# A change to a kernel

A Trainium2 kernel in raw Bass. Each change is traced through the code before it is run; then its result is given, and at the end why.

## The inputs

From the reference program:

~~~python
D_MODEL = 1024
BATCH = 1
SEQ = 512
DEPTH = 1
CHUNK = 64
MIX_WIDTH = D_MODEL
ATTN_WIDTH = MIX_WIDTH // 2
N_HEADS = 8
HEAD_DIM = ATTN_WIDTH // N_HEADS
POOL_WIDTH = MIX_WIDTH - ATTN_WIDTH
POOL_WINDOWS = (2, 4, 8, 16)
N_POOL_GROUPS = len(POOL_WINDOWS)
POOL_GROUP = POOL_WIDTH // N_POOL_GROUPS
IN_WIDTH = 3 * ATTN_WIDTH + N_HEADS + POOL_WIDTH
D_FF = -(-(8 * D_MODEL) // (3 * 256)) * 256
Q_BLOCK = 128
EPS = 1e-6
DEPTH_2 = 2
ROPE_THETA = 500000.0
NORM_EPS = 1e-6
N_MIXERS = 2
DA_HEADS = 8
DA_HEAD_DIM = D_MODEL // (2 * DA_HEADS)
DA_ROT = DA_HEAD_DIM // 4
MLA_HEADS = 16
MLA_Q_RANK = 384
MLA_KV_RANK = 256
MLA_NOPE = 64
MLA_ROPE = 32
MLA_V = 64
FFN_HIDDEN = 2816
CONV_WIDTH = 3
N_DA_LAYERS = (DEPTH_2 + N_MIXERS - 1) // N_MIXERS
N_MLA_LAYERS = DEPTH_2 // N_MIXERS
_drawn_inputs = setup_inputs
def setup_inputs(seed=0):
    out = dict(first_inputs(seed))
    for name, value in second_inputs(seed + 1).items():
        if name != "x":
            out[name + "_2"] = value
    return out
def setup_inputs(seed=0):
    import zlib
    import numpy as np
    out = dict(_drawn_inputs(seed))
    spreads = {}
    factors = {'attn_norm_g_2': 4.182,
     'ffn_norm_g_2': 6.633,
     'da_lam_q1_2': 8.0,
     'da_subln_g_2': 7.915,
     'mla_q_norm_g_2': 21.463,
     'mla_kv_norm_g_2': 23.728,
     'ffn_conv_b_2': 6.418,
     'final_norm_g_2': 32.286}
    for name, (base, spread) in spreads.items():
        noise = np.random.default_rng([zlib.crc32(name.encode()), seed]).standard_normal(out[name].shape)
        drawn = base * np.exp(spread * noise) if base else spread * noise
        out[name] = __import__('jax').numpy.asarray(drawn.astype(out[name].dtype))
    for name, factor in factors.items():
        out[name] = (out[name] * factor).astype(out[name].dtype)
    return out
~~~

## The kernel

This version passes the check below. Parts that the changes do not touch are left out, as marked.

~~~python
from contextlib import ExitStack
import concourse.bass as bass
from concourse import mybir
P = 128
S = 512
D = 1024
SLOT = 1024
FW = 528
EPS = 1e-6
PARTS = (range(0, 4), range(4, 8), range(8, 11))
BIG = float(2.0 ** 100)
F32 = mybir.dt.float32
# ... lines 13 to 16 left out
C_ID, C_MA, C_MC, C_IH, C_ONE = 0, 128, 256, 384, 576
# ... lines 18 to 27 left out
NT, NFS, NB, NRAW, NSP = 36, 9, 8, 2, 3
STN = 8
WAIT = "wait"
SIGNALS = {
    "load": {}, "tri_load": {}, "bf_load": {}, "lam_load": {}, "fin_load": {}, "out_store": {},
    "whi": {"act": 1}, "wlo": {"dve": 1}, "hi": {"act": 1}, "lo": {"dve": 1},
    "gemm_f": {"pe": 1}, "gemm_t": {"pe": 1}, "mix": {"pe": 1}, "add": {"dve": 1},
    "warm": {"pe": 1}, "x_turn": {"pe": 1}, "x_copy_a": {"act": 1}, "x_copy_v": {"dve": 1},
    "vec": {"pe": 1, "act": 1}, "cvec": {"pe": 1, "act": 1}, "consts": {"act": 1}, "blank": {"pool": 1},
# ... lines 37 to 43 stand in the diff
    "value_two": {"pe": 1}, "o_rest": {"dve": 1}, "o_both": {"dve": 1},
    "z_inverse": {"dve": 1}, "o_low": {"act": 1}, "o_sum": {"dve": 1}, "z_wide": {"pool": 1}, "spread": {"pe": 1},
    "o_sq": {"act": 1}, "o_copy": {"act": 1}, "o_scale": {"dve": 1},
    "gate_in": {"dve": 2}, "gate_exp": {"act": 2}, "gate_log": {"dve": 2}, "gate_zero": {"pool": 1}, "gate_sum": {"pe": 1},
    "gate_rows": {"dve": 2},
# ... lines 49 to 55 stand in the diff
class Step:
    def __init__(self, kind, fields):
        self.kind = kind
        for name, value in fields.items():
            object.__setattr__(self, name, value)
class Group:
    done = turned = two = False
    gated = True
    heads = 8
class Slot:
    def __init__(self, i):
        self.i, self.free, self.ready = i, [], []
class Ring:
    def __init__(self, n):
        self.fr = [Slot(i) for i in range(n)]
    def get(self):
        s = self.fr.pop(0)
        s.ready = []
        return s
    def put(self, s, *done):
        s.free = list(done)
        self.fr.append(s)
# ... lines 78 to 80 left out
    def wait_ge(self, sem, count):
        if self.past.get(id(sem), 0) < count:
            self.past[id(sem)] = count
            self.e.wait_ge(sem, count)
def counts(items):
    out = []
    for x in items:
        if isinstance(x, list):
            out += counts(x)
        elif x is not None:
            out.append(x)
    return out
LAG = {"pe": 100.0, "act": 40.0, "dve": 40.0, "pool": 120.0}
# ... lines 94 to 100 left out
def takes(kind, eng, f):
    def mm(n):
        return max(110.0, n / 2.26)
    def act(n, cols=0):
        return 170.0 + 93.0 * cols + 0.83 * n
    def dve(n):
        return 150.0 + 1.04 * n
# ... lines 108 to 113 stand in the diff
            return 3 * len(f["xs"]) * mm(f["width"])
        if kind == "mix":
            return 3 * mm(512)
# ... lines 117 to 129 left out
    if eng == "act":
        if kind in ("hi", "square"):
            return act(width_of(f["src"]), 0 if isinstance(f["scale"], float) else 1)
        if kind == "exp":
            return act(width_of(f["src"]), 1) + 290
        if kind == "tok_lat":
# ... lines 136 to 142 stand in the diff
        if kind == "lo":
            n = width_of(f["src"])
            return dve(n) if f["scale"] is None else 1.45 * dve(n) if f["from_x"] else 1.1 * dve(n)
# ... lines 146 to 150 left out
            return 190.0 + 220 + 240 + 1.0 * width_of(f["p1"])
        if kind == "wlo":
# ... lines 153 to 159 stand in the diff
def build(nc, a, out):
    with ExitStack() as ctx:
# ... lines 162 to 165 left out
        XT = sb("XT", [P, 8, S], F32)
        RAW = sb("RAW", [P, NRAW, SLOT], F32)
        WH = sb("WH", [P, NSP, SLOT], F32R)
        WL = sb("WL", [P, NSP, SLOT], F32R)
        R = sb("R", [P, NT, S], F32R)
        KT = sb("KT", [P, 16, S], F32R)
        PT = sb("PT", [P, 2, 20 * P], F32R)
        FS = sb("FS", [P, NFS, FW], F32)
        TOKS = [sb(f"TOK{n}", [P, 4, 676], F32) for n in range(2)]
        TOK = TOKS[0]
        RC = sb("RC", [P, 448], F32R)
        CN = sb("CN", [P, C_END], F32)
        VEC = sb("VEC", [P, V_END], F32)
        SM = sb("SM", [P, 672], F32)
        BK = [ctx.enter_context(nc.psum_tensor(f"bk{i}", [P, S], F32)) for i in range(NB)]
        on = {f"{kind}_{eng}": sem(f"{kind}_{eng}") for kind, engs in SIGNALS.items() for eng in engs}
# ... lines 182 to 186 left out
        s_kpe = sem("s_kpe")
        IDN, ONES = CN[:, C_ID:C_ID + P], CN[:, C_ONE:C_ONE + P]
        MASK_C, MASK_H, UPPER, LOWER = RC[:, 0:P], RC[:, P:2 * P], RC[:, 320:448], RC[:, 256:384]
# ... lines 190 to 192 left out
        def emit(kind, **fields):
            for eng, n in SIGNALS[kind].items():
                name = f"{kind}_{eng}"
                fields[eng + "0"] = made.get(name, 0)
                made[name] = fields[eng + "0"] + n
                newest[eng] = fields[eng] = (on[name], made[name])
            steps.append(Step(kind, fields))
            return steps[-1]
        strands, ready_at, free_at, tiled = [], {}, dict.fromkeys(LAG, 0.0), [False]
        def at_time(done):
            return ready_at.get((id(done[0]), done[1]), 0.0)
        def begins(eng, after):
            return max([free_at[eng]] + [at_time(d) + LAG[eng] for d in after])
        def emit(kind, **fields):
            t = None
            for eng, n in SIGNALS[kind].items():
                name = f"{kind}_{eng}"
                fields[eng + "0"] = made.get(name, 0)
                made[name] = fields[eng + "0"] + n
                newest[eng] = fields[eng] = (on[name], made[name])
                if n:
                    t = max(t or 0.0, begins(eng, fields.get("after", ())))
                    t += takes(kind, eng, fields)
                    if eng == "pe" and (kind == "pair") != tiled[0]:
                        t += 195.0
                        tiled[0] = kind == "pair"
                    ready_at[id(on[name]), made[name]] = t
                    free_at[eng] = t - HIDDEN[eng]
            st = Step(kind, fields)
            steps.append(st)
            return st
        def step(kind, **fields):
            return kind, fields
# ... lines 226 to 234 left out
        def spawn(gen, rank=1):
            serial[0] += 1
            strands.append(Strand(gen, (rank, serial[0])))
            return strands[-1]
# ... lines 239 to 271 left out
        def bank(use="one"):
            while not banks.fr or taken[use] >= cap[use]:
                yield None
            taken[use] += 1
            b = banks.get()
            b.use = use
            return b
        def put_bank(b, *done):
            taken[b.use] -= 1
            banks.put(b, *done)
# ... lines 282 to 291 left out
        def fill(pair, n=0):
# ... lines 293 to 310 left out
        def halves(dst_h, dst_l, src, after, scale=None, free=(), from_x=False):
            hi = yield step("hi", dst=dst_h, src=src, scale=1.0 if scale is None else scale, after=counts([*after, *free]))
            lo = yield step("lo", dst=dst_l, src=src, high=dst_h, scale=scale, from_x=from_x, after=[hi.act])
            return lo.dve
        def split_pair(pair, src, after, scale=None, rows=slice(0, P), from_x=False):
# ... lines 316 to 319 left out
        chunks = []
        def chunk(nk, width, *pieces):
            chunks.append((nk, width, pieces))
        def wap(w, r0, nk, c0, cw):
            return w[r0:r0 + nk * P, c0:c0 + cw].rearrange("(t p) c -> p t c", p=P)
# ... lines 325 to 327 left out
        m_in, uq, ukv, m_o = a["mla_w_in_2"][0], a["mla_w_uq_2"][0], a["mla_w_ukv_2"][0], a["mla_w_o_2"][0]
# ... lines 329 to 348 left out
        def plan_ffn(part, pieces, down, kept=False):
# ... lines 350 to 368 left out
        for part in range(len(PARTS)):
# ... lines 370 to 373 left out
        for g in (0, 1, 2):
            plan_rows(da_o, g * 256, 2)
# ... lines 376 to 389 stand in the diff
            plan_rows(m_o, g * 256, 2)
        plan_last_rows(m_o, 768)
        for part in range(len(PARTS)):
            plan_ffn(part, ((up2[1], 0), (up2[1], 2816)), dn2[1], part == len(PARTS) - 1)
        landed, lands, w_split, w_low, w_used = [], {}, {}, {}, {}
        kept = len(chunks) - 2 * len(PARTS[-1])
        def home(n):
            m, j = chunks[n][0] * chunks[n][1], n - kept
            if j < 0:
                return WH[:, n % NSP, 0:m], WL[:, n % NSP, 0:m]
# ... lines 400 to 405 stand in the diff
            landed.append(raw_cnt[n % NRAW])
        at, wires = [0], [0.0]
        def coming(n, t):
            nk, width, _ = chunks[n]
# ... lines 410 to 427 left out
        def weights():
            n = at[0]
            at[0] += 1
            while n not in w_low:
                yield None
            return n, chunks[n][0], w_low[n].dve
        def newest_use():
            return w_used[at[0] - 1]
        def gemm_f(X, nk_total, nm, evict, m0=0):
# ... lines 437 to 452 left out
        def gemm_t(X, nk_total, width, evict):
            bk, k = [None] * 4, 0
            while k < nk_total:
                n, nk, split = yield from weights()
                xs = [X[k + j] for j in range(nk)]
                while any(x.ready is None for x in xs):
                    yield None
                for t in range(4):
                    if bk[t] is None:
                        bk[t] = yield from bank("gemm")
                    st = yield step("gemm_t", n=n, t=t, bank=bk[t].i, o=0, width=width, xs=[(x.h.i, x.l.i) for x in xs], start=k == 0,
                                    stop=k + nk == nk_total, after=counts([split, *[x.ready for x in xs], *(bk[t].free if k == 0 else [])]))
                    if t == 3:
                        w_used[n] = st.pe
                    if k + nk == nk_total:
                        spawn(evict(t, bk[t], st.pe))
                k += nk
        def root(x, n, inv_d, after):
            v = small(n)
            st = yield step("root_in", x=x, v=v, inv_d=inv_d, after=counts(after))
            return (yield from root_of(v, n, st.dve))
# ... lines 474 to 606 left out
        kfree = [[] for _ in range(16)]
        kready = [None] * 16
# ... lines 609 to 615 left out
        ready_at[id(s_raw[0]), landed[0]], ready_at[id(s_raw[1]), landed[1]] = 5700.0, 6400.0
# ... lines 617 to 677 left out
        def turn_heads(tok, c0, width, n, after, ups, put):
            b = yield from bank()
            st = yield step("heads", bank=b.i, tok=tok, c0=c0 + n * width, width=width, after=counts([b.free, after]))
            ups.append(st.pe)
            done = yield from put(n, BK[b.i], st.pe)
            put_bank(b, *done)
        def q_tiles(rows, Q):
            def put(n, bank, done):
                lo = yield from split_pair(Q[n], bank[0:rows, :], [done], rows=slice(0, rows))
                return [lo]
            return put
        def k_pair(base):
            def put(n, bank, done):
                i = base + 4 * n
                lo = yield from halves(KT[:, i, :], KT[:, i + 1, :], bank[:, :], [done], None, [kfree[i + x] for x in range(4)])
# ... lines 693 to 707 stand in the diff
            heads = [(n, c) for n in range(len(pairs)) for c in ((0, 1) if gated else (0,))]
            order = [(n, spec) for n in range(len(pairs)) for spec in bundles]
# ... lines 710 to 984 left out
        def evict_v(G, t, src, done, r, view):
            while G.V[t // 2].h is None:
                yield None
            h, l = G.V[t // 2].h, G.V[t // 2].l
            if G.two:
                own = (h, l)[t % 2]
                sides = R[:, own.i, :].rearrange("p (h x c) -> p h x c", x=2, c=64)
                dh, dl, free = sides[:, :, 0, :], sides[:, :, 1, :], own.free
                src = src if view else src.rearrange("p (h c) -> p h c", c=64)
            else:
                o, free = (t % 2) * 256, h.free + l.free
                dh, dl = R[:, h.i, o:o + 256], R[:, l.i, o:o + 256]
                if view:
                    dh, dl = (d.rearrange("p (h c) -> p h c", c=64) for d in (dh, dl))
            lo = yield from halves(dh, dl, src, [done], r[:, t:t + 1], free)
            G.vr.append(lo)
            if len(G.vr) == 4:
                G.vready = G.vr
            return lo
        def new_group(G, nq):
            G.kbase = 8 * (kset[0] % 2)
# ... lines 1006 to 1014 left out
        def qkv_group(G, g, N, kind, spent, prior=None, before=None):
# ... lines 1016 to 1062 left out
            def turn_k(n):
                while before and not before.valued:
                    yield None
                yield from turn_heads(g % 2, 256, P, n, G.cut, G.ups, k_pair(G.kbase))
                G.split += 1
                G.turned = G.split == 4
# ... lines 1069 to 1074 left out
            def ev_v(t, bk, done):
                while N.rooted is None:
                    yield None
                res = []
                if extra:
                    st = yield step("tok_f", dst=G.flog[:, t * 8:t * 8 + 8], src=BK[bk.i][:, 256:264], r=N.r[:, t:t + 1],
                                    after=counts([done, N.rooted]))
                    res.append(st.act)
                    G.tflog.append(st.act)
                lo = yield from evict_v(G, t, BK[bk.i][:, 0:256], done, N.r, False)
                put_bank(bk, lo, *res)
# ... lines 1086 to 1242 left out
        Gs = [Group() for _ in range(4)]
        for G in Gs:
# ... lines 1245 to 1252 left out
        def lam_sums():
# ... lines 1254 to 1260 left out
            st = yield step("lam", ls=ls, subg=subg, after=[st.act])
            for G in Gs:
# ... lines 1263 to 1269 stand in the diff
            G.two = True
        def ev_lat(NM, c0, width):
            def ev(t, bk, done):
                while NM.rooted is None or len(Gs[2].ups) < 4:
                    yield None
                st = yield step("tok_lat", t=t, c0=c0, width=width, bank=bk.i, r=NM.r[:, t:t + 1],
                                after=counts([done, Gs[2].ups, NM.rooted]))
                lat.toks.append(st.act)
# ... lines 1278 to 1294 stand in the diff
            free = counts([jk.free, lat.toks[n - 4:n]])
            for t in range(4):
                st = yield step("lat_sq", dst=FS[:, jk.i, 0:width], src=TOK[:, t, c0:c0 + width], z=ssq[:, o + t:o + t + 1],
                                after=free)
                free = [st.act]
            fsl.put(jk, st.act)
# ... lines 1301 to 1362 stand in the diff
                if g < 2:
                    st = yield step("mask_query", tok=tok, after=G.tq)
                    lat.masked[tok] = st.pool
# ... lines 1366 to 1369 left out
                t1, t2 = (FS[:, s.i, o:o + 256].rearrange("p (t h c) -> p t h c", t=4, c=16) for o in (0, 256))
                st = yield step("rope", v1=v[:, :, :, 64:80], v2=v[:, :, :, 80:96], cs=cs, sn=sn, t1=t1, t2=t2,
# ... lines 1372 to 1395 stand in the diff
            if g == 3:
                for pair in CX:
                    drop(pair, newest_use())
        fgg = small(8)
        def products():
# ... lines 1401 to 1431 left out
            for g in range(4):
                prior, before = (Gs[g - 1] if g else A1), (Gs[g - 2] if g > 1 else None)
# ... lines 1434 to 1446 left out
            NM = last.n
            cap["gemm"], cap["one"] = 5, 4
            for f in range(5):
# ... lines 1450 to 1457 stand in the diff
                yield from mla_group(Ms[g], g, Ms[g - 1] if g else None, Ms[g - 2] if g > 1 else None)
            for g in (1, 2):
                yield from till(Ms[g])
# ... lines 1461 to 1467 left out
        def way_out(O):
# ... lines 1469 to 1473 left out
            for ts, pieces in (((0, 1), whole), ((2,), whole), ((3,), parted)):
# ... lines 1475 to 1486 left out
                for j, piece in order:
                    if len(ws) == j:
                        ws.append((yield from weights()))
                    n, nk, split = ws[j]
                    xs = O[2 * (j // 2):2 * (j // 2) + 2]
                    while any(x.ready is None for x in xs):
                        yield None
                    for t in ts:
# ... lines 1495 to 1498 left out
                        w_used[n] = b.full = st.pe
                for t in ts:
# ... lines 1501 to 1507 stand in the diff
            b = yield from bank()
            st = yield step("out_turn", t=t, c=c, bank=b.i, after=counts([b.free, *x_done[4 * c:4 * c + 4]]))
# ... lines 1510 to 1512 left out
        def block_out(t, pieces, bs, xs, gb):
            z, v = small(len(pieces)), [small(1) for _ in pieces]
            for n, ((c, o, width), b) in enumerate(zip(pieces, bs)):
# ... lines 1516 to 1522 left out
                if n == 0:
                    part = yield step("root_in", x=z[:, 0:1], v=v[0], inv_d=1.0 / D, after=[sq.act])
                    gained = yield step("out_gain", dst=x.dst, g=FS[:, gb[0].i, 0:S], after=[sq.act, (s_fin, 32)])
                else:
                    part = yield step("out_in", v=v[n], z=z[:, n:n + 1], w=v[n - 1], after=[sq.act, part.dve])
            r, rooted = yield from root_of(v[-1], 1, part.dve)
# ... lines 1529 to 1600 left out
        def tensor_program(e):
            w = Engine(e)
            def three(dst, lh, ll, rh, rl, start, stop):
                e.matmul(dst, lh, rh, start=start, stop=False)
                e.matmul(dst, lh, rl, start=False, stop=False)
                return e.matmul(dst, ll, rh, start=False, stop=stop)
            def turn(dst, src, ident=IDN):
                return e.transpose(dst, src, ident)
            for st in steps:
# ... lines 1610 to 1612 left out
                if k == "gemm_f":
                    for done in st.after:
                        w.wait_ge(*done)
                    nk, width, _ = chunks[st.n]
                    m, top = st.m * P, len(st.xs) - 1
                    wh, wl = (x.rearrange("p (t c) -> p t c", c=width) for x in home(st.n))
                    for j, (xh, xl) in enumerate(st.xs):
                        mm = three(BK[st.bank][:, :], wh[:, j, m:m + P], wl[:, j, m:m + P], R[:, xh, :], R[:, xl, :],
                                   st.start and j == 0, st.stop and j == top)
                    mm.then_inc(on["gemm_f_pe"], 1)
                elif k == "gemm_t":
                    for done in st.after:
                        w.wait_ge(*done)
                    nk, width, _ = chunks[st.n]
                    t, top = slice(st.t * P, st.t * P + P), len(st.xs) - 1
                    wh, wl = (x.rearrange("p (t c) -> p t c", c=width) for x in home(st.n))
                    dst, cs = BK[st.bank][:, 0:st.width], slice(st.o, st.o + st.width)
                    for j, (xh, xl) in enumerate(st.xs):
                        e.matmul(dst, R[:, xh, t], wh[:, j, cs], start=st.start and j == 0, stop=False)
# ... lines 1632 to 1637 stand in the diff
                    wh, wl = (x[:, st.n % NSP, st.m * P:st.m * P + P] for x in (WH, WL))
                    three(BK[st.bank][:, :], wh, wl, R[:, st.x[0], :], R[:, st.x[1], :], True, True).then_inc(on["mix_pe"], 1)
                elif k == "warm":
                    for done in st.after:
                        w.wait_ge(*done)
                    e.matmul(BK[st.bank][:, :], R[:, st.i, 0:P], R[:, st.i, :], start=True, stop=True).then_inc(on["warm_pe"], 1)
                elif k == "x_turn":
                    for done in st.after:
                        w.wait_ge(*done)
                    for t in range(4):
                        mm = turn(BK[st.bank][:, t * P:t * P + P], st.src[t])
                    mm.then_inc(on["x_turn_pe"], 1)
# ... lines 1650 to 1653 left out
                elif k == "cvec":
# ... lines 1655 to 1657 left out
                    for n in range(4):
                        mm = turn(BK[st.bank][:, 88 * n:88 * n + 88], st.src[:, n * P:n * P + P], CN[0:88, C_ID:C_ID + 88])
# ... lines 1660 to 1735 left out
                elif k == "value_two":
                    for done in st.after:
                        w.wait_ge(*done)
                    for j, (v, o) in enumerate(st.vs):
                        g0, n = (5 * (3 - j) if st.odd else 6 * j + 1) * P, (4 - j) * P
                        e.matmul(BK[st.bank][:, j * P:S], R[:, v, o:o + P], PT[:, 0, g0:g0 + n], start=j == 0, stop=False)
                        mm = e.matmul(BK[st.bank][:, j * P:S], R[:, v, o:o + P], PT[:, 1, g0:g0 + n], start=False, stop=j == 3)
                    mm.then_inc(on["value_two_pe"], 1)
                elif k == "gate_sum":
# ... lines 1745 to 1747 left out
                    for n in range(4):
                        mm = e.matmul(BK[st.bank][:, n * P:S], st.lf[:, n * P:n * P + P], st.tri[:, 0:S - n * P],
                                      start=n == 0, stop=n == 3)
                    mm.then_inc(on["gate_sum_pe"], 1)
                elif k == "out_turn":
                    for done in st.after:
                        w.wait_ge(*done)
                    for f in range(4):
                        mm = turn(BK[st.bank][:, f * P:f * P + P], XT[:, 4 * st.c + f, st.t * P:st.t * P + P])
                    mm.then_inc(on["out_turn_pe"], 1)
        def vector_program(e):
# ... lines 1759 to 1761 left out
            for st in steps:
                k = st.kind
# ... lines 1764 to 1773 stand in the diff
                    high = st.high.bitcast(F32)
                    if st.scale is None:
                        e.tensor_tensor(st.dst, st.src, high, ALU.subtract).then_inc(on["lo_dve"], 1)
                    else:
                        times_add(st.dst, st.src, st.scale, high, ALU.mult, ALU.subtract).then_inc(on["lo_dve"], 1)
                elif k == "add":
                    for done in st.after:
                        w.wait_ge(*done)
                    e.tensor_tensor(XT[:, st.m, :], BK[st.bank][:, :], XT[:, st.m, :], ALU.add).then_inc(on["add_dve"], 1)
# ... lines 1783 to 1909 left out
                elif k == "settle":
                    for done in st.after:
                        w.wait_ge(*done)
                    times_add(XT[:, st.f, :], XT[:, st.f, :], col(V_FG + st.f), st.bc, ALU.mult, ALU.mult).then_inc(on["settle_dve"], 1)
# ... lines 1914 to 1920 left out
                elif k == "lam":
                    for done in st.after:
                        w.wait_ge(*done)
                    e.tensor_tensor(st.ls[:, 2:3], st.ls[:, 1:2], st.ls[:, 0:1], ALU.subtract).then_inc(on["lam_dve"], 1)
                    w.wait_ge(on["lam_dve"], st.dve0 + 1)
# ... lines 1926 to 1935 stand in the diff
                    e.tensor_scalar(st.dst, st.src, float(96 ** -0.5), None, ALU.mult).then_inc(on["q_root_dve"], 1)
                    w.wait_ge(*st.dve)
                elif k == "out_in":
                    for done in st.after:
                        w.wait_ge(*done)
                    times_add(st.v, st.z, 1.0 / D, st.w, ALU.mult, ALU.add).then_inc(on["out_in_dve"], 1)
                elif k == "out_gain":
                    for done in st.after:
                        w.wait_ge(*done)
                    e.tensor_tensor(st.dst, st.dst, st.g, ALU.mult).then_inc(on["out_gain_dve"], 1)
                elif k == "out_add":
                    for done in st.after:
                        w.wait_ge(*done)
                    e.tensor_tensor(st.dst, st.src, st.dst, ALU.add).then_inc(on["out_add_dve"], 1)
                elif k == "out_scale":
                    for done in st.after:
                        w.wait_ge(*done)
                    times_add(st.dst, st.dst, st.r, st.g, ALU.mult, ALU.mult).then_inc(on["out_scale_dve"], 1)
        def scalar_program(e):
# ... lines 1955 to 1961 left out
            for at_step, st in enumerate(steps):
                k = st.kind
                if k == "whi":
                    nk, width, _ = chunks[st.n]
                    r, m = st.n % NRAW, nk * width
# ... lines 1967 to 1973 stand in the diff
                    e.activation(st.dst, st.src, ACT.Copy, scale=st.scale).then_inc(on["hi_act"], 1)
                elif k == "x_copy_a":
                    for done in st.after:
                        w.wait_ge(*done)
                    e.activation(XT[:, st.f, :], BK[st.bank][:, :], ACT.Copy).then_inc(on["x_copy_a_act"], 1)
                elif k == "vec":
                    w.wait_ge(*st.pe)
                    e.activation(VEC[:, st.lo:st.hi], BK[st.bank][:, st.lo:st.hi], ACT.Copy).then_inc(on["vec_act"], 1)
                    w.wait_ge(*st.act)
                elif k == "cvec":
                    w.wait_ge(*st.pe)
                    e.activation(VEC[:, V_CV:V_END], BK[st.bank][:, 0:352], ACT.Copy).then_inc(on["cvec_act"], 1)
# ... lines 1986 to 2008 left out
                elif k == "out_root":
                    for done in st.after:
                        w.wait_ge(*done)
                    e.activation(st.dst, st.dst, ACT.Copy, scale=st.r).then_inc(on["out_root_act"], 1)
                elif k == "over_copy":
                    for done in st.after:
                        w.wait_ge(*done)
                    e.activation(st.dst, BK[st.bank][:, :], ACT.Copy).then_inc(on["over_copy_act"], 1)
                elif k == "tok_qk":
# ... lines 2018 to 2020 left out
                    e.activation(TOKS[st.tok][:, st.t, 256:512], BK[st.bank][:, 256:512], ACT.Copy, scale=st.rk).then_inc(on["tok_qk_act"], 1)
                elif k == "tok_q":
                    for done in st.after:
                        w.wait_ge(*done)
# ... lines 2025 to 2035 stand in the diff
                    dst = TOK[:, st.t, st.c0:st.c0 + st.width]
                    e.activation(dst, BK[st.bank][:, 0:st.width], ACT.Copy, scale=st.r).then_inc(on["tok_lat_act"], 1)
                elif k == "tok_f":
                    for done in st.after:
                        w.wait_ge(*done)
                    e.activation(st.dst, st.src, ACT.Copy, scale=st.r).then_inc(on["tok_f_act"], 1)
                elif k == "key_row":
# ... lines 2043 to 2045 left out
                    e.activation(st.dst, st.src, ACT.Copy, scale=sel).then_inc(on["key_row_act"], 1)
                elif k == "exp":
                    for done in st.after:
                        w.wait_ge(*done)
                    e.activation(st.dst, st.src, ACT.Exp, scale=1.0, bias=st.bias, accum_out=st.z).then_inc(on["exp_act"], 1)
# ... lines 2051 to 2203 left out
~~~

## The check

Each version is built for the chip and then run in the instruction-level simulator with its race detector on. The run must end, and the outputs must be finite and agree with the reference within bounds. A version can fail by a data race, a semaphore race, a deadlock, NaN or inf, wrong values, a read of memory that it has not written, or a refusal by the build. The simulator fills memory that was never written with NaN and refuses most reads of bytes that still belong to an earlier tile.

## Change 1, to the kernel above

~~~diff
--- before.py
+++ after.py
@@ -37,7 +37,7 @@
     "square": {"act": 1}, "acc": {"pool": 1}, "sums": {"pe": 1}, "root_in": {"dve": 1}, "root_ez": {"dve": 1}, "root_exp": {"act": 2}, "root_out": {"dve": 3},
     "eighth": {"dve": 1}, "both_in": {"dve": 2}, "both_out": {"dve": 2},
     "over": {"pe": 1}, "over_copy": {"act": 1},
-    "tok_qk": {"act": 1}, "tok_q": {"act": 1}, "tok_k": {"act": 1}, "tok_lat": {"act": 1}, "tok_f": {"act": 1},
+    "tok_qk": {"act": 1}, "tok_q": {"act": 1}, "kv_scale": {"dve": 1}, "kv_f": {"pe": 1}, "kv_t": {"pe": 1}, "tok_lat": {"act": 1}, "tok_f": {"act": 1},
     "rope": {"pool": 3}, "heads": {"pe": 1},
     "key_row": {"act": 1}, "score": {"pe": 1}, "pair": {"pe": 1}, "max": {"dve": 1}, "exp": {"act": 1},
     "p_one": {"dve": 2}, "p_two": {"dve": 3}, "z_sq": {"dve": 1}, "turn": {"pe": 1}, "value": {"pe": 1},
@@ -49,7 +49,7 @@
     "scaled": {"dve": 1}, "silu": {"act": 1}, "tap2": {"act": 1}, "tap1": {"dve": 1}, "tap0": {"dve": 1},
     "prod": {"dve": 1}, "u_zero": {"pool": 1}, "window": {"pool": 1}, "ramp": {"pool": 1}, "less": {"dve": 1},
     "fg_cols": {"dve": 1}, "settle": {"dve": 1}, "lam_in": {"dve": 1}, "lam_exp": {"act": 1}, "lam": {"dve": 3},
-    "lat_sq": {"act": 1}, "kv_mean": {"dve": 1}, "q_root": {"dve": 1}, "kpe_copy": {}, "mask_key": {"pool": 1}, "mask_query": {"pool": 1},
+    "lat_sq": {"act": 1}, "q_root": {"dve": 1}, "kpe_copy": {}, "mask_key": {"pool": 1}, "mask_query": {"pool": 1},
     "out_turn": {"pe": 1}, "out_copy": {"act": 1}, "out_add": {"dve": 1}, "out_sq": {"act": 1}, "out_in": {"dve": 1},
     "out_gain": {"dve": 1}, "out_root": {"act": 1}, "out_scale": {"dve": 1},
 }
@@ -108,6 +108,10 @@
     if eng == "pe":
         if kind == "gemm_f":
             return 3 * len(f["xs"]) * mm(512)
+        if kind == "kv_f":
+            return 6 * mm(512)
+        if kind == "kv_t":
+            return 12 * mm(256)
         if kind == "warm":
             return 430.0
         if kind == "gemm_t":
@@ -136,7 +140,7 @@
             return act(f["width"], 1)
         if kind == "whi":
             return 210.0 + 0.83 * f["m"]
-        return {"tap2": 805.0, "silu": 625.0, "tok_qk": 890.0, "tok_q": 584.0, "tok_k": 482.0, "o_copy": 683.0,
+        return {"tap2": 805.0, "silu": 625.0, "tok_qk": 890.0, "tok_q": 584.0, "o_copy": 683.0,
                 "key_row": 710.0, "root_exp": 450.0, "lat_sq": 660.0, "consts": 510.0, "vec": 220.0, "cvec": 470.0, "tok_f": 270.0,
                 "gate_exp": 500.0, "lam_exp": 210.0}.get(kind, 600.0)
     if eng == "dve":
@@ -153,7 +157,7 @@
             return 175.0 + 1.07 * f["m"]
         return {"add": 682.0, "tap1": 743.0, "tap0": 743.0, "settle": 745.0, "root_in": 165.0, "root_ez": 165.0,
                 "root_out": 570.0, "both_in": 370.0, "both_out": 370.0, "eighth": 170.0, "lam_in": 500.0, "lam": 500.0,
-                "gate_in": 400.0, "gate_log": 560.0, "gate_rows": 1450.0, "out_in": 160.0, "z_sq": 160.0, "kv_mean": 170.0, "z_inverse": 160.0, "q_root": 170.0, "fg_cols": 160.0}.get(kind, 690.0)
+                "gate_in": 400.0, "gate_log": 560.0, "gate_rows": 1450.0, "out_in": 160.0, "z_sq": 160.0, "kv_scale": 1230.0, "z_inverse": 160.0, "q_root": 170.0, "fg_cols": 160.0}.get(kind, 690.0)
     if kind == "rope":
         return 5000.0 if width_of(f["v1"]) == 256 else 2100.0
     return {"acc": 1675.0, "window": 1250.0, "ramp": 220.0, "z_wide": 1300.0}.get(kind, 120.0)
@@ -376,14 +380,21 @@
         plan_last_rows(da_o, 768)
         for part in range(len(PARTS)):
             plan_ffn(part, ((up2[0], 0), (up2[0], 2816)), dn2[0])
+        for k, n in ((0, 3), (3, 3), (6, 2)):
+            chunk(n, 288, (0, wap(m_in, k * P, n, 384, 288)))
         for k in range(0, 8, 2):
             chunk(2, 384, (0, wap(m_in, k * P, 2, 0, 384)))
-        for k, n in ((0, 3), (3, 3), (6, 2)):
-            chunk(n, 288, (0, wap(m_in, k * P, n, 384, 288)))
+        keyed = set()
+        def plan_kv(g):
+            keyed.add(len(chunks))
+            chunk(2, 512, (0, wap(ukv, 0, 2, g * 512, 512)))
         for g in range(4):
+            if g == 0:
+                plan_kv(g)
             chunk(2, 384, (0, wap(uq, 0, 2, g * 384, 384)))
             chunk(1, 384, (0, wap(uq, 256, 1, g * 384, 384)))
-            chunk(2, 512, (0, wap(ukv, 0, 2, g * 512, 512)))
+            if g:
+                plan_kv(g)
             if g == 2:
                 plan_rows(m_o, 0, 2)
         for g in (1, 2):
@@ -400,6 +411,16 @@
             pairs = [KT[:, 2 * q:2 * q + 2, :].rearrange("p a c -> p (a c)") for q in range(8)]
             pairs += [PT[:, x, y * SLOT:y * SLOT + SLOT] for x in (0, 1) for y in (0, 1)]
             return pairs[j], pairs[len(PARTS[-1]) * 2 + j]
+        def sides(n, view):
+            if n in keyed:
+                return view.rearrange("p (u x c) -> p x u c", x=2, c=64)
+            return view
+        def split_sides(n, view):
+            if n in keyed:
+                return view.rearrange("p (x u c) -> p x u c", x=2, c=64)
+            return view
+        def keys_or_values(n, x):
+            return (w[:, x * 512:x * 512 + 512].rearrange("p (t c) -> p t c", c=256) for w in home(n))
         raw_cnt = [0] * NRAW
         for n, (nk, width, pieces) in enumerate(chunks):
             raw_cnt[n % NRAW] += 16 * len(pieces)
@@ -693,15 +714,6 @@
                 kready[i] = [lo]
                 return [lo]
             return put
-        def k_tiles64(base):
-            def put(n, bank, done):
-                i = base + 2 * n
-                while i not in lat.k:
-                    yield None
-                lo = yield from halves(KT[0:64, i, :], KT[0:64, i + 1, :], bank[0:64, :], [done], None, kfree[i] + kfree[i + 1])
-                kready[i] = [lo, lat.k[i]]
-                return [lo]
-            return put
         def paired(groups, kind, lag, bundles):
             gated = kind == "fg"
             pairs = [(G, h) for G in groups for h in (0, 1)]
@@ -1263,7 +1275,7 @@
                 G.nlam, G.subg = ls[:, 3:4], subg
         lat = Group()
         lat.k, lat.ups, lat.toks, lat.masked = {}, [], [], {}
-        lat.rooted = None
+        lat.rooted = lat.scaled = None
         CX = [Pair() for _ in range(5)]
         Ms = [Group() for _ in range(4)]
         for G in Ms:
@@ -1278,17 +1290,18 @@
                 put_bank(bk, st.act)
             return ev
         def turn_lat(f):
-            n = 4 if f < 3 else 8
-            while len(lat.toks) < n:
+            n = 8 if f < 3 else 4
+            while len(lat.toks) < n or n == 4 and lat.scaled is None:
                 yield None
             yield from fill(CX[f])
             b = yield from bank()
-            st = yield step("heads", bank=b.i, tok=0, c0=f * P, width=P, after=counts([b.free, lat.toks[n - 4:n]]))
+            st = yield step("heads", bank=b.i, tok=0, c0=f * P, width=P,
+                            after=counts([b.free, lat.toks[n - 4:n] if f < 3 else lat.scaled]))
             lat.ups.append(st.pe)
             lo = yield from split_pair(CX[f], BK[b.i][:, :], [st.pe], col(V_QN + f))
             put_bank(b, lo)
         def sq_lat(ssq, c0, width, o):
-            n = 4 if c0 == 0 else 8
+            n = 8 if c0 == 0 else 4
             while len(lat.toks) < n:
                 yield None
             jk = yield from fslot()
@@ -1301,62 +1314,100 @@
             return st.act
         def latents():
             ssq, rqs = small(8), small(4)
-            yield from sq_lat(ssq, 0, 384, 0)
-            lat.squared = yield from sq_lat(ssq, 384, 256, 4)
-            st = yield step("kv_mean", x=ssq[:, 4:8], after=[lat.squared])
-            r, rooted = yield from root(ssq[:, 0:8], 8, 1.0 / 384, [st.dve])
-            lat.rkv, lat.rqs = r[:, 4:8], rqs
-            st = yield step("q_root", dst=rqs, src=r[:, 0:4], after=[rooted])
-            lat.rooted = st.dve
+            squared = yield from sq_lat(ssq, 384, 256, 4)
+            r, rooted = yield from root(ssq[:, 4:8], 4, 1.0 / 256, [squared])
+            st = yield step("kv_scale", dst=TOK[:, :, 384:640], r=r, after=[rooted])
+            lat.scaled = st.dve
+            lat.squared = yield from sq_lat(ssq, 0, 384, 0)
+            r, rooted = yield from root(ssq[:, 0:4], 4, 1.0 / 384, [lat.squared])
+            st = yield step("q_root", dst=rqs, src=r, after=[rooted])
+            lat.rqs, lat.rooted = rqs, st.dve
         def kpe():
-            while len(lat.toks) < 8:
+            while len(lat.toks) < 4:
                 yield None
+            toks = lat.toks[0:4]
             masked = yield step("mask_key", after=[])
             cs, sn = (CN[:, o:o + 64].rearrange("p (t c) -> p t c", c=16) for o in (C_CML, C_SML))
             s = yield from fslot()
             t1, t2 = (FS[:, s.i, o:o + 64].rearrange("p (t c) -> p t c", c=16) for o in (0, 64))
             st = yield step("rope", v1=TOK[:, :, 640:656], v2=TOK[:, :, 656:672], cs=cs, sn=sn, t1=t1, t2=t2,
-                            after=counts([s.free, lat.toks]))
+                            after=counts([s.free, toks]))
             fsl.put(s, st.pool)
+            while lat.scaled is None:
+                yield None
             b = yield from bank()
-            st = yield step("heads", bank=b.i, tok=0, c0=576, width=100, after=counts([b.free, masked.pool, st.pool, lat.toks]))
+            st = yield step("heads", bank=b.i, tok=0, c0=576, width=100, after=counts([b.free, masked.pool, st.pool, lat.scaled]))
             lat.ups.append(st.pe)
             four = BK[b.i][64:100, :].unsqueeze(1).to_broadcast([36, 4, S])
             lo = yield from halves(KT[64:100, 0:8:2, :], KT[64:100, 1:8:2, :], four, [st.pe], None, counts(kfree[0:8]))
             for i in range(0, 8, 2):
                 lat.k[i] = lo
             put_bank(b, lo)
-            while len(Ms[0].kups) < 4:
+            while len(Ms[0].kin) < 4:
                 yield None
-            emit("kpe_copy", i0=8, i1=16, after=counts([lo, Ms[0].kups[3], kfree[8:16]]))
-            ready_at[id(s_kpe), 16] = at_time(Ms[0].kups[3]) + 8500.0
+            emit("kpe_copy", i0=8, i1=16, after=counts([lo, Ms[0].kin[3], kfree[8:16]]))
+            ready_at[id(s_kpe), 16] = at_time(Ms[0].kin[3]) + 8500.0
             for i in range(8, 16, 2):
                 lat.k[i] = (s_kpe, 16)
         for G in Ms:
-            G.kups = []
+            G.kin = []
         def mla_group(G, g, prior, before):
             new_group(G, 4)
             G.heads, G.turned = 0, True
-            G.tq, G.tk, G.qups, G.rope = [], [], [], None
+            G.tq, G.qups, G.rope = [], [], None
             tok = 1 - g % 2
             in_line(G.V, G.O, *[[q] for q in G.Q])
-            def free(part):
-                used = Gs[3].ups if g == 0 else lat.ups if g == 1 else before.qups if part == "q" else before.kups
+            def ev_q(t, bk, done):
+                used = Gs[3].ups if g == 0 else lat.ups if g == 1 else before.qups
                 while lat.rooted is None or len(used) < (6 if g == 1 else 4):
                     yield None
-                return [used, lat.squared] if g == 1 else used
-            def ev_q(t, bk, done):
-                after = yield from free("q")
-                st = yield step("tok_q", tok=tok, t=t, bank=bk.i, r=lat.rqs[:, t:t + 1], after=counts([done, after, lat.rooted]))
+                st = yield step("tok_q", tok=tok, t=t, bank=bk.i, r=lat.rqs[:, t:t + 1],
+                                after=counts([done, used, lat.squared, lat.rooted]))
                 G.tq.append(st.act)
                 put_bank(bk, st.act)
-            def ev_kv(t, bk, done):
-                bv = BK[bk.i][:, :].rearrange("p (h c) -> p h c", c=128)
-                after = yield from free("k")
-                st = yield step("tok_k", tok=tok, t=t, src=bv[:, :, 0:64], r=lat.rkv[:, t:t + 1], after=counts([done, after, lat.rooted]))
-                G.tk.append(st.act)
-                lo = yield from evict_v(G, t, bv[:, :, 64:128], done, lat.rkv, True)
-                put_bank(bk, st.act, lo)
+            def ev_k(m, bk, done):
+                while before and not before.valued:
+                    yield None
+                for n in (2 * m, 2 * m + 1):
+                    i, rows = G.kbase + 2 * n, slice(64 * (n % 2), 64 * (n % 2) + 64)
+                    while i not in lat.k or len(G.kin) < n:
+                        yield None
+                    lo = yield from halves(KT[0:64, i, :], KT[0:64, i + 1, :], BK[bk.i][rows, :], [done], None, kfree[i] + kfree[i + 1])
+                    kready[i] = [lo, lat.k[i]]
+                    G.kin.append(lo)
+                put_bank(bk, *G.kin[2 * m:2 * m + 2])
+            def ev_v(ts, bk, done):
+                pair, both = G.V[ts[0] // 2], []
+                while pair.h is None:
+                    yield None
+                for o, own in ((0, pair.h), (256, pair.l)):
+                    src = BK[bk.i][:, o:o + 256].rearrange("p (h c) -> p h c", c=64)
+                    own_sides = R[:, own.i, :].rearrange("p (h x c) -> p h x c", x=2, c=64)
+                    hi = yield step("hi", dst=own_sides[:, :, 0, :], src=src, scale=1.0, after=counts([done, own.free]))
+                    both.append((own_sides, src))
+                for own_sides, src in both:
+                    lo = yield step("lo", dst=own_sides[:, :, 1, :], src=src, high=own_sides[:, :, 0, :], scale=None, from_x=False,
+                                    after=counts([hi.act, pair.h.free, pair.l.free]))
+                    G.vr.append(lo.dve)
+                put_bank(bk, lo.dve)
+                if len(G.vr) == 4:
+                    G.vready = G.vr
+            def keys_values():
+                n, _, split = yield from weights()
+                xs = CX[3:5]
+                while any(x.ready is None for x in xs):
+                    yield None
+                after = [split, *[x.ready for x in xs]]
+                for m in (0, 1):
+                    b = yield from bank("gemm")
+                    st = yield step("kv_f", n=n, m=m, bank=b.i, xs=[(x.h.i, x.l.i) for x in xs], after=counts([after, b.free]))
+                    spawn(ev_k(m, b, st.pe))
+                for ts in ((0, 1), (2, 3)):
+                    b = yield from bank("gemm")
+                    st = yield step("kv_t", n=n, ts=ts, bank=b.i, xs=[(x.h.i, x.l.i) for x in xs], after=counts([after, b.free]))
+                    if ts[0]:
+                        w_used[n] = st.pe
+                    spawn(ev_v(ts, b, st.pe))
             def turn_in():
                 while len(G.tq) < 4:
                     yield None
@@ -1372,24 +1423,21 @@
                                 after=counts([s.free, G.tq]))
                 fsl.put(s, st.pool)
                 G.rope = [st.pool, lat.masked[tok]]
-            def turn_k(n):
-                while len(G.tk) < 4 or before and not before.valued or len(G.kups) < n:
-                    yield None
-                kready[G.kbase + 2 * n] = None
-                yield from turn_heads(tok, 400, 64, n, G.tk, G.kups, k_tiles64(G.kbase))
             def turn_q(n):
-                while G.rope is None or G.Q[n].h is None or len(G.qups) < n or len(G.kups) < n + 1:
+                while G.rope is None or G.Q[n].h is None or len(G.qups) < n:
                     yield None
                 yield from turn_heads(tok, 0, 100, n, G.rope, G.qups, q_tiles(100, G.Q))
-                while kready[G.kbase + 2 * n] is None or G.heads < n:
+                while len(G.kin) <= n or G.heads < n:
                     yield None
                 G.heads += 1
             spawn(turn_in())
             for n in range(4):
-                spawn(turn_k(n))
                 spawn(turn_q(n))
+            if g == 0:
+                yield from keys_values()
             yield from gemm_t(CX[0:3], 3, 384, ev_q)
-            yield from gemm_t(CX[3:5], 2, 512, ev_kv)
+            if g:
+                yield from keys_values()
             if g == 2:
                 yield from till(before)
                 yield from residual(before.O, 2)
@@ -1450,8 +1498,8 @@
                 spawn(turn_lat(f), 0)
             spawn(latents(), 0)
             spawn(kpe(), 0)
+            yield from gemm_t(NM.X, 8, 288, ev_lat(NM, 384, 288))
             yield from gemm_t(NM.X, 8, 384, ev_lat(NM, 0, 384))
-            yield from gemm_t(NM.X, 8, 288, ev_lat(NM, 384, 288))
             NM.free_x(newest_use())
             attention(Ms, 4)
             for g in range(4):
@@ -1501,7 +1549,7 @@
                     spawn(block_out(t, pieces, [bk[t, piece] for piece in pieces], [xt[t, 0], xt[t, 1]], gb), 0)
         def x_back(t, c, x):
             x.slot = x.ready = None
-            x.free, x.dst = counts([Ms[3].qups, Ms[3].kups]), TOK[:, t, 0:S]
+            x.free, x.dst = counts([Ms[3].qups]), TOK[:, t, 0:S]
             if c:
                 x.slot = yield from fslot()
                 x.free, x.dst = x.slot.free, FS[:, x.slot.i, 0:S]
@@ -1632,6 +1680,27 @@
                         e.matmul(dst, R[:, xl, t], wh[:, j, cs], start=False, stop=False)
                         mm = e.matmul(dst, R[:, xh, t], wl[:, j, cs], start=False, stop=st.stop and j == top)
                     mm.then_inc(on["gemm_t_pe"], 1)
+                elif k == "kv_f":
+                    for done in st.after:
+                        w.wait_ge(*done)
+                    m, top = st.m * P, len(st.xs) - 1
+                    wh, wl = keys_or_values(st.n, 0)
+                    for j, (xh, xl) in enumerate(st.xs):
+                        mm = three(BK[st.bank][:, :], wh[:, j, m:m + P], wl[:, j, m:m + P], R[:, xh, :], R[:, xl, :],
+                                   j == 0, j == top)
+                    mm.then_inc(on["kv_f_pe"], 1)
+                elif k == "kv_t":
+                    for done in st.after:
+                        w.wait_ge(*done)
+                    top = len(st.xs) - 1
+                    wh, wl = keys_or_values(st.n, 1)
+                    for o, at_t in zip((0, 256), st.ts):
+                        t, dst = slice(at_t * P, at_t * P + P), BK[st.bank][:, o:o + 256]
+                        for j, (xh, xl) in enumerate(st.xs):
+                            e.matmul(dst, R[:, xh, t], wh[:, j, :], start=j == 0, stop=False)
+                            e.matmul(dst, R[:, xl, t], wh[:, j, :], start=False, stop=False)
+                            mm = e.matmul(dst, R[:, xh, t], wl[:, j, :], start=False, stop=j == top)
+                    mm.then_inc(on["kv_t_pe"], 1)
                 elif k == "mix":
                     for done in st.after:
                         w.wait_ge(*done)
@@ -1764,10 +1833,10 @@
                 if k == "wlo":
                     nk, width, _ = chunks[st.n]
                     r, m = st.n % NRAW, nk * width
-                    high, low = home(st.n)
-                    for done in st.after:
-                        w.wait_ge(*done)
-                    e.tensor_tensor(low, RAW[:, r, 0:m], high.bitcast(F32), ALU.subtract).then_inc(on["wlo_dve"], 1)
+                    high, low = (split_sides(st.n, x) for x in home(st.n))
+                    for done in st.after:
+                        w.wait_ge(*done)
+                    e.tensor_tensor(low, sides(st.n, RAW[:, r, 0:m]), high.bitcast(F32), ALU.subtract).then_inc(on["wlo_dve"], 1)
                 elif k == "lo":
                     for done in st.after:
                         w.wait_ge(*done)
@@ -1926,10 +1995,11 @@
                     e.tensor_scalar(st.ls[:, 3:4], st.ls[:, 2:3], -0.2, None, ALU.add).then_inc(on["lam_dve"], 1)
                     e.tensor_scalar(st.subg, col(V_SL), 0.8, None, ALU.mult).then_inc(on["lam_dve"], 1)
                     w.wait_ge(*st.dve)
-                elif k == "kv_mean":
-                    for done in st.after:
-                        w.wait_ge(*done)
-                    e.tensor_scalar(st.x, st.x, 384.0 / 256.0, None, ALU.mult).then_inc(on["kv_mean_dve"], 1)
+                elif k == "kv_scale":
+                    for done in st.after:
+                        w.wait_ge(*done)
+                    r = st.r.unsqueeze(2).to_broadcast([P, 4, 256])
+                    e.tensor_tensor(st.dst, st.dst, r, ALU.mult).then_inc(on["kv_scale_dve"], 1)
                 elif k == "q_root":
                     for done in st.after:
                         w.wait_ge(*done)
@@ -1967,7 +2037,7 @@
                     w.wait_ge(s_raw[r], landed[st.n])
                     for done in st.after:
                         w.wait_ge(*done)
-                    e.activation(home(st.n)[0], RAW[:, r, 0:m], ACT.Copy).then_inc(on["whi_act"], 1)
+                    e.activation(split_sides(st.n, home(st.n)[0]), sides(st.n, RAW[:, r, 0:m]), ACT.Copy).then_inc(on["whi_act"], 1)
                 elif k == "hi":
                     for done in st.after:
                         w.wait_ge(*done)
@@ -2025,11 +2095,6 @@
                     dst = TOKS[st.tok][:, st.t, 0:400].rearrange("p (h c) -> p h c", c=100)[:, :, 0:96]
                     src = BK[st.bank][:, 0:384].rearrange("p (h c) -> p h c", c=96)
                     e.activation(dst, src, ACT.Copy, scale=st.r).then_inc(on["tok_q_act"], 1)
-                elif k == "tok_k":
-                    for done in st.after:
-                        w.wait_ge(*done)
-                    dst = TOKS[st.tok][:, st.t, 400:656].rearrange("p (h c) -> p h c", c=64)
-                    e.activation(dst, st.src, ACT.Copy, scale=st.r).then_inc(on["tok_k_act"], 1)
                 elif k == "tok_lat":
                     for done in st.after:
                         w.wait_ge(*done)
~~~

### Trace

1. The hunks in order.
   - SIGNALS drops `tok_k` and `kv_mean`, and adds `kv_scale`, `kv_f` and `kv_t`.
   - Cost entries follow the same names.
   - Chunk plan: the 288-wide `m_in` chunks now precede the 384-wide ones, `keyed` records the ukv chunk numbers, and group 0's ukv chunk precedes its uq chunks.
   - `sides`, `split_sides` and `keys_or_values` give views of RAW, WH and WL.
   - `k_tiles64` goes.
   - `turn_lat`, `sq_lat`, `latents` and `kpe` swap the kv and q halves; `kv_scale` writes `TOK[:, :, 384:640]`.
   - `mla_group` gets `ev_k`, `ev_v` and `keys_values`. Keys go from PSUM to KT with no token turn.
   - `products` swaps the two latent `gemm_t` calls, and `x_back` drops `kups`.
   - The engine programs gain `kv_f`, `kv_t` and `kv_scale`, and `wlo` and `whi` use the views.

2. Weight order. `weights()` takes chunks by `at[0]`. Planned: 288 chunks of 3, 3 and 2 tiles, then four 384 chunks, ukv 0, uq 0 (2+1), uq 1 (2+1), ukv 1. Consumed: `gemm_t(NM.X, 8, 288, ...)`, `gemm_t(NM.X, 8, 384, ...)`, then for g=0 `keys_values()` before uq, and for g>0 uq before `keys_values()`. At g=2 the plan places `plan_rows(m_o, 0, 2)` after ukv 2, and the code runs `residual(before.O, 2)` after `keys_values`. The orders agree.

3. Column view of a keyed chunk. RAW holds 2 tiles by 512, m=1024. With `"p (u x c) -> p x u c", x=2, c=64`, u is 8 and index u = t*4+h, because a head is 128 columns: 64 key, then 64 value. The destination `"p (x u c)"` puts keys in 0:512 and values in 512:1024. `keys_or_values(n, x)` takes 512 columns as `(t c)` with c=256: tile t, head h, 64 columns. The layouts match. Both sides are [P,2,8,64], three free dims. `wlo` views `high` and `low` alike, so the differences land beside their highs. Is `home(n)` the short slot for these? `j < 0` holds for ukv, which precedes the last FFN part, so it returns `WH[:, n % NSP, 0:1024]`. Closed.

4. `kv_f` for m=0: columns 0:128 are heads 0 and 1, giving output rows 0:64 for head 0 and 64:128 for head 1. `xs = CX[3:5]`, contraction 256, two tiles. `ev_k` for m=0 handles n=0 with rows 0:64 and n=1 with rows 64:128; for m=1, n=2 and n=3. `KT[0:64, i, :]` receives `BK[rows]`, so for odd n an input starts at partition 64 and the output at 0.

5. Is the odd case legal? `hi` is one ScalarE Copy from PSUM partitions 64:128 to SBUF partitions 0:64. Then `lo` has `st.scale is None`? `halves(..., None, ...)` passes `scale=None`, so `e.tensor_tensor(st.dst, st.src, high, subtract)` reads PSUM 64:128 and SBUF 0:64. The Trainium skill's VectorE page limits two SBUF inputs starting in different quadrants; here one input is PSUM and one SBUF, so `is_A` is false. The existing `kpe` path reads `BK[64:100]` into `KT[64:100]`, which does not shift partitions. Does any shown rule require input and output on equal partitions? None does; the model `held(X)` speaks of different start quadrants for inputs and output as ordinary, and start 64 is a quadrant boundary. The operand has one PSUM tensor only, as the PSUM page requires.

6. Normalisation. Before, K and V were scaled by `lat.rkv` after the product. Now `kv_scale` multiplies TOK 384:640 by r per token before the turn. r is [P,4], `unsqueeze(2).to_broadcast([P,4,256])` against [P,4,256]: shapes agree. `root(ssq[:,4:8], 4, 1/256)` gives the kv mean directly, replacing the 384/256 factor. `turn_lat` for f=3,4 waits for `lat.scaled`; its columns f*128 = 384:640 are right. `evict_v` loses its scale, as `ev_v` uses scale 1.0. `V_QN+f` still gives gains per feature. Values agree.

7. `kv_scale` races? It writes 384:640 after `rooted`, which follows `lat_sq` reading the same columns, four ACT reads chained with `free = [st.act]`. `tok_lat` writes precede. `kpe`'s rope touches 640:672, disjoint. The `heads` step in `kpe` reads 576:676 and waits `lat.scaled`, `st.pool` and `masked.pool`: 576:640 is covered, while only rows 64:100 of the turn are used. Closed.

8. `lat.toks` order: `ev_lat` appends by four. The 288 pass comes first, so toks[0:4] are kv; the q pass gives toks[4:8]. Could a q eviction append before all kv evictions? Each waits on the same condition and ACT work is stepped by strands spawned in order, so kv strands lead. The banks of the second pass are also obtained after. `n=4` uses `toks[n-4:n]` = 0:4, and `n=8` gives 4:8. Match.

9. `tok_q` overwriting TOK. tok = 1 - g%2, so g=0 uses TOKS[1], whose prior readers are `Gs[3].ups`. g=1 uses TOKS[0], with `lat.ups` at 6 (five turns plus kpe) and `lat.squared`, the q square. Was the kv square read finished? `kv_scale` follows it, and `turn_lat` for f=3 follows that. g=2 waits `before.qups`. TOKS[1] 400:656 is no longer written by the MLA groups. The mask columns inside 0:400 keep `mask_query`.

10. `lat.scaled` and pool waits. `kpe` waits `len(Ms[0].kin) < 4` before `kpe_copy` to slots 8:16, and `ev_k` for g=0 needs `lat.k[i]` for i in 0..6, set before that. For g=1, i in 8..14 is set afterwards. No cycle: `kin` for g=0 needs only kpe's first half, and `keys_values` needs CX[3:5] from `lat.scaled`, independent of q. kpe_copy's read of rows 64:100 in KT 0:2 is ordered against g=2's rewriting? Those g=2 halves write rows 0:64 only. A wait on `kin[3]` alone stands: `s_kpe` waits `lo`, the writer of its source.

11. Bank holding. `keys_values` at g=0 takes four gemm banks (cap 5); the `ev_k` evictions free their two when `lat.k` exists. `kpe` needs a "one" bank, cap 4, out of NB=8. `turn_lat` strands for f<3 wait for toks 8, produced by the q pass, which finished issuing before; they take banks when ready. `ev_v` needs `pair.h`, from `in_line(G.V, ...)`. `bank("gemm")` of 5 leaves 3 for "one". The `ev_q` condition `lat.rooted` depends on `latents`, which needs only FS slots. No circular hold in the printed lines.

12. Two PSUM groups in `kv_t`: offsets 0 and 256 of one bank, each with `start=j == 0`. The second start clears bits over the whole bank, but the first group has stopped, so its data stays. Both evictions wait the final increment, so no read runs beside the second group.

13. `ev_v` layout: ts=(0,1) goes to pair V[0], h for t=0 and l for t=1, matching `own = (h, l)[t % 2]` of `evict_v`; sides x=0 high, x=1 low. The first `hi` for h waits `own.free` only, the second waits l's. The `lo` steps wait `hi.act` of the last `hi`, which on in-order ACT increments covers the first. `G.vr` gains two per call, four in all, so `G.vready` is set. `put_bank(bk, lo.dve)` uses the last DVE increment; the first `lo` precedes it on that FIFO, and `hi` reads are covered through `hi.act`.

14. `ev_k` `put_bank` frees on `kin[2m:2m+2]`. m=1 waits `len(G.kin) < n` with n=2, so the indices hold. `kready[i] = None` was removed with `turn_k`; `turn_q` now gates `G.heads` on `len(G.kin) <= n`, so a stale `kready` from two groups back is not used. `ev_k` waits `before.valued` before writing KT, and `kfree` is the slot-read wait.

15. `w_used[n]` for ukv is the second `kv_t`, last on PE's queue; MATMULs complete in program order, so `kv_f` is covered. `x_back` drops `kups`: TOKS[0] readers are `Ms[3].qups`, since tok for g=3 is 0.

16. No failing line was found. The riskiest new access is `ev_k`'s read of `BK[bk.i][64:128]` into `KT[0:64]`; its `[done]` and `kfree` waits order it, and its quadrant starts are aligned. The residual doubt is an engine-partition check or slot shortage in left-out code. The forecast is a pass.

Verdict before the run: it passes the check (chance of passing: 77 in 100).

### Result

The version passed the check. It also gave the right result on a Trainium2 chip.

## Why change 1 passed

A near version failed with a data race:

~~~text
PsumBankConflict: PSUM bank conflict (core 0): DVE READ(bk6) and the earlier Activation READ(bk6) both use PSUM bank 6, partitions 0-31, and nothing orders them: the earlier instruction is Activation instruction #789 and engine DVE is only synchronized with Activation instructions through #787.
Prior Instruction I-16424 : ACT Activation wait:S[q_root_dve]>=1 out=[dt.float32r@R_set+13824:[[18432, 128], [128, 4], [1, 64]]] in=[dt.float32@bk6_set+256:[[512, 128], [1, 256]], 0, 1, 0] func=ActivationFunctionType.Copy  update:S[hi_act]++1
[cut]
~~~

From that version to this one:

~~~diff
--- before.py
+++ after.py
@@ -1009,5 +1009,5 @@
                 if view:
                     dh, dl = (d.rearrange("p (h c) -> p h c", c=64) for d in (dh, dl))
-            lo = yield from halves(dh, dl, src, [done], None if r is None else r[:, t:t + 1], free)
+            lo = yield from halves(dh, dl, src, [done], r[:, t:t + 1], free)
             G.vr.append(lo)
             if len(G.vr) == 4:
@@ -1378,8 +1378,19 @@
                 put_bank(bk, *G.kin[2 * m:2 * m + 2])
             def ev_v(ts, bk, done):
-                for t in ts:
-                    src = BK[bk.i][:, 256 * (t % 2):256 * (t % 2) + 256].rearrange("p (h c) -> p h c", c=64)
-                    lo = yield from evict_v(G, t, src, done, None, True)
-                put_bank(bk, lo)
+                pair, both = G.V[ts[0] // 2], []
+                while pair.h is None:
+                    yield None
+                for o, own in ((0, pair.h), (256, pair.l)):
+                    src = BK[bk.i][:, o:o + 256].rearrange("p (h c) -> p h c", c=64)
+                    own_sides = R[:, own.i, :].rearrange("p (h x c) -> p h x c", x=2, c=64)
+                    hi = yield step("hi", dst=own_sides[:, :, 0, :], src=src, scale=1.0, after=counts([done, own.free]))
+                    both.append((own_sides, src))
+                for own_sides, src in both:
+                    lo = yield step("lo", dst=own_sides[:, :, 1, :], src=src, high=own_sides[:, :, 0, :], scale=None, from_x=False,
+                                    after=counts([hi.act, pair.h.free, pair.l.free]))
+                    G.vr.append(lo.dve)
+                put_bank(bk, lo.dve)
+                if len(G.vr) == 4:
+                    G.vready = G.vr
             def keys_values():
                 n, _, split = yield from weights()
~~~

The easiest break is in `ev_v`. `kv_t` puts two token tiles in one PSUM bank, at columns 0 and 256, and each needs a ScalarE `hi` read and a VectorE `lo` read.

The Trainium skill's PSUM page states the rule: two engines must not touch one bank × 32-partition quadrant at the same time. Disjoint columns do not help, and two reads collide too.

This version emits both `hi` steps first, keeps their views in `both`, and only then emits the `lo` steps with `after=counts([hi.act, pair.h.free, pair.l.free])`. There `hi` is the last one, so no VectorE read of the bank starts before both ScalarE reads are done. `put_bank(bk, lo.dve)` then frees the bank after the last `lo`.

The near version ran `hi` and `lo` per tile through `evict_v`, so a tile's `lo` waited only for its own `hi`. Its message names a ScalarE Copy of `bk6_set+256`, the second half, updating `hi_act`, against a `DVE READ(bk6)` ordered only through Activation instruction #787, not #789. The DVE instruction is not printed, but the second tile's `lo` waits for that tile's own `hi`, which is #789, so the unordered read is the first tile's `lo`.

`ev_k` also interleaves the engines on one bank, but its two heads sit on rows 0:64 and 64:128, which are different quadrants.

The trace in hindsight. The forecast was right, but on partial reasons. Step 13 quoted the deciding wait, on `hi.act` of the last `hi`, yet used it only for data and bank release. Step 12 asked about the matmul against the readers; no step asked about ScalarE reading beside VectorE, the one conflict the near version shows.

Step 13, "waits `own.free` only", is false: `counts([done, own.free])` also holds the matmul's increment. Step 11, "which needs only FS slots", is false: `latents` also waits in `sq_lat` for `len(lat.toks)` to reach 4 and then 8, and takes `small` space. Step 6, "`evict_v` loses its scale", is false: the change leaves `evict_v` and its `r[:, t:t + 1]` as they were, and `mla_group` no longer calls it.

The pass on simulator and chip settles step 5's partition shift and step 16's doubt about slots for this build. Step 8's ordering of strands rests on scheduler lines left out.

To carry over. When a change packs two results into one PSUM bank and both ScalarE and VectorE evict them, check that each VectorE read is ordered against every ScalarE read of that bank and quadrant, not just against its own half's.
